# A change to a kernel

A Trainium2 kernel in raw Bass. Each change is traced through the code before it is run; then its result is given, and at the end why.

## The inputs

From the reference program:

~~~python
D_MODEL = 1024
BATCH = 1
SEQ = 256
DEPTH = 1
CONV_C = 1024
CONV_W = 31
FOX_HEADS = 16
FOX_HD = 64
FOX_W = FOX_HEADS * FOX_HD
Q_BLOCK = 128
IN_SPLITS = (CONV_C, CONV_C, FOX_W, FOX_W, FOX_W, FOX_HEADS, D_MODEL, D_MODEL)
IN_COLS = sum(IN_SPLITS)
PEER_HEADS = 8
PEER_NKEYS = 128
PEER_EXPERTS = PEER_NKEYS * PEER_NKEYS
PEER_DK = 256
PEER_TOPK = 16
PEER_CHUNK = 128
EPS = 1e-6
NEG = -1e30
MEM_LEN = 256
MIX_WIDTH = 768
N_BRANCHES = 3
RNN_BLOCKS = 8
RNN_BLOCK = MIX_WIDTH // RNN_BLOCKS
RNN_CONV = 4
LRU_C = 8.0
GLA_HEADS = 4
GLA_DK = MIX_WIDTH // 2 // GLA_HEADS
GLA_DV = MIX_WIDTH // GLA_HEADS
GLA_LOW_RANK = 16
GLA_NORMALIZER = 16.0
GLA_CHUNK = 64
MEM_HEADS = 4
MEM_HEAD_DIM = MIX_WIDTH // MEM_HEADS
D_FF = 3 * D_MODEL
FFN_CONV = 3
IN_SPLITS_2 = (MIX_WIDTH, GLA_HEADS * GLA_DK, GLA_HEADS * GLA_DK, GLA_HEADS * GLA_DV,
             GLA_HEADS * GLA_DV, GLA_LOW_RANK, MEM_HEADS * MEM_HEAD_DIM, N_BRANCHES * D_MODEL)
N_IN = sum(IN_SPLITS_2)
def setup_inputs(seed=0):
    out = dict(first_inputs(seed))
    for name, value in second_inputs(seed + 1).items():
        if name != "x":
            out[name + "_2"] = value
    return out
def setup_inputs(seed=0):
    import zlib
    import numpy as np
    out = dict(_drawn_inputs(seed))
    spreads = {}
    factors = {'norm_mix_2': 3.541,
     'rnn_conv_b_2': 23.264,
     'rg_b_a_2': 200.0,
     'rg_b_x_2': 64.0,
     'gla_b_decay_2': 21.751,
     'gla_norm_2': 8.0,
     'mem_norm_2': 8.0,
     'norm_ffn_2': 12.233,
     'ffn_conv_b_2': 24.776,
     'final_norm_2': 23.399}
    for name, (base, spread) in spreads.items():
        noise = np.random.default_rng([zlib.crc32(name.encode()), seed]).standard_normal(out[name].shape)
        drawn = base * np.exp(spread * noise) if base else spread * noise
        out[name] = __import__('jax').numpy.asarray(drawn.astype(out[name].dtype))
    for name, factor in factors.items():
        out[name] = (out[name] * factor).astype(out[name].dtype)
    return out
~~~

## The kernel

This version passes the check below. Parts that the changes do not touch are left out, as marked.

~~~python
from contextlib import ExitStack
import math
import numpy as np
import concourse.bass as bass
from concourse import mybir
F32 = mybir.dt.float32
F32R = mybir.dt.float32r
BF16 = mybir.dt.bfloat16
F16 = mybir.dt.float16
U32 = mybir.dt.uint32
ALU = mybir.AluOpType
ACT = mybir.ActivationFunctionType
AX = mybir.AxisListType
P = 128
# ... lines 15 to 20 left out
TILE = 1024
RAW = 2
BANKS = 4
# ... lines 24 to 42 left out
GCHUNK = 64
# ... lines 44 to 69 left out
class Chunk:
    def __init__(self, index, raw, bank, split):
        self.index = index
        self.raw = raw
        self.bank = bank
        self.split = split
# ... lines 76 to 79 left out
def plan_chunks():
    plan, order = {}, []
    landings, holder, bank_uses = {}, {}, [0] * BANKS
    banked_so_far, splits, tenant = 0, 0, 0
    def section(name, count, banked=True, split=True, tiles=(0, 1), transfers=1):
        nonlocal banked_so_far, splits, tenant
        plan[name] = []
        for _ in range(count):
            c = Chunk(len(order), len(order) % RAW, banked_so_far % BANKS, splits if split else None)
            for v in tiles:
                at = (c.raw, v)
# ... lines 91 to 98 left out
            if split:
                splits += 1
                tenant = c.index + 1
            order.append(c)
            plan[name].append(c)
    for j in range(4):
        section(f"conv_in{j}", 2)
    section("f", 1, split=False, tiles=(1,))
    for name in ("q", "k", "v", "ga", "gb"):
        section(name, 4)
    for name in ("conv_out", "fox_out", "mix_out"):
        section(name, 4)
    section("peer_q", 8)
    section("keys", 1, banked=False, split=False)
    section("u", P // 2)
    section("ev", P // 2, banked=False)
    section("mem_k", 3)
    section("mem_v", 3)
    section("z_rnn", 3)
    section("dec", 1, split=False, tiles=(1,))
    for name, count in (("zqk", 3), ("zv", 3), ("zmq", 3), ("gate0", 4), ("zg", 3), ("branch0", 4),
                        ("gate2", 4), ("branch2", 4), ("gate1", 4), ("branch1", 4), ("out2", 4)):
        section(name, count, transfers=3 if name.startswith("branch") else 1)
    section("up", KF)
    section("down", 3 * 4, banked=False)
    return plan, order
def build(nc, t):
    plan, order = plan_chunks()
    ctx = ExitStack()
    with ctx:
        def sb(name, shape, dt=F32):
            return ctx.enter_context(nc.sbuf_tensor(name, shape, dt))
        def sem(name):
            return ctx.enter_context(nc.semaphore(name))
        gemm = [ctx.enter_context(nc.psum_tensor(f"gemm{i}", [P, 512], F32)) for i in range(BANKS)]
        aux = [ctx.enter_context(nc.psum_tensor(f"aux{i}", [P, 512], F32)) for i in range(4)]
# ... lines 135 to 142 stand in the diff
        sb("ahead_of_h", [P, 8])
        h_hi = sb("h_hi", [P, KD, T], F32R)
        with nc.sbuf_tensor("mem_sq", [P, KD, T], F32) as mem_sq:
            pass
        h_lo = sb("h_lo", [P, KD, T], F32R)
        sb("behind_h", [P, 8])
        std = sb("std", [P, T])
        rstd = sb("rstd", [P, T])
        params = sb("params", [P, NPAR])
        ones = sb("ones", [P, P])
        ident = sb("ident", [P, P])
        zeros = sb("zeros", [P, P], BF16)
        iota = sb("iota", [P, P])
        keep = sb("keep", [P, T])
        epsc = sb("epsc", [P, 1])
        root = sb("root", [P, 1])
        with nc.sbuf_tensor("small", [P, 15 * T], F32) as small:
            pass
        mem_lo = sb("mem_lo", [P, KD, T], F32R)
        sb("small_rest", [P, 7 * T])
        with nc.sbuf_tensor("big", [P, P * T], F32) as big:
            pass
        y_hi = sb("y_hi", [P, KD, T], F32R)
        y_lo = sb("y_lo", [P, KD, T], F32R)
        m_lo = sb("m_lo", [P, KD, T], F32R)
        f_hi = sb("f_hi", [P, KF, T], F32R)
        f_lo = sb("f_lo", [P, KF, T], F32R)
        x_hi = sb("x_hi", [P, KD, T], F32R)
        x_lo = sb("x_lo", [P, KD, T], F32R)
        AT_M, AT_X, AFTER_X = (n * KD * T for n in (2, 9, 11))
# ... lines 173 to 238 left out
        a_hi, a_lo = [act_parts[:, i:i + 4, :].rearrange("p (c v) t -> p c v t", c=2) for i in (0, 4)]
# ... lines 240 to 279 left out
        third = [slice(n * KD, (n + 1) * KD) for n in range(3)]
# ... lines 281 to 299 left out
        hi_ready = [sem(f"hi_ready{v}") for v in range(2)]
        lo_ready = [sem(f"lo_ready{v}") for v in range(2)]
# ... lines 302 to 305 left out
        (params_in, consts, gained, ffn_scaled, squared, paired, sumsq, stdev, rstd_done, normed, h_ready, h_rounded, h_split,
# ... lines 307 to 310 left out
         ob_ready, mix_ready) = [sem(n) for n in (
# ... lines 312 to 316 left out
             "ob_ready mix_ready").split()]
        (keys_scored, keys_moved, topk_done, gate_exp, gates_ready, routed_psum, routed,
         mem_rounded, mem_split, a_rounded, a_split, x2_done, experts_done, experts_turned) = [sem(n) for n in (
             "keys_scored keys_moved topk_done gate_exp gates_ready routed_psum routed "
             "mem_rounded mem_split a_rounded a_split x2_done experts_done experts_turned").split()]
# ... lines 322 to 326 left out
        (mem_in, rg_in, wdec_in, pads2, rnn_conv, rg_psum, rg_moved, lam_abs, lam_exp, lam_ln, lam_ready,
         la_ready, a_ready, tanh_ready, w_ready, root_ready, ig_used, rnn_done,
         dec_psum, gla_y, gla_abs, gla_soft, gla_sum, gla_exp, gla_qk, kend_psum, kend_moved,
         gla_scored, gla_scores_moved, gla_masked, states_psum, states_done, o_psum, o_squared,
         o_sumsq, o_std, out_b_done, sg_sig, gate0_on,
         outa_rounded, outa_split, outb_rounded, outb_split, outc_rounded, outc_split,
         m_rounded, m_split, a_folded,
         ms_psum, ms_max, ms_exp, ms_probs, mpT_psum, mpT_moved, mo_psum, mo_moved, merge_done,
         ffn_first, ffn_conv, ffn_gelu, ffn_act, ffn_rounded, ffn_split, x4_done, stored) = [sem(n) for n in (
             "mem_in rg_in wdec_in pads2 rnn_conv rg_psum rg_moved lam_abs lam_exp lam_ln lam_ready "
             "la_ready a_ready tanh_ready w_ready root_ready ig_used rnn_done "
             "dec_psum gla_y gla_abs gla_soft gla_sum gla_exp gla_qk kend_psum kend_moved "
             "gla_scored gla_scores_moved gla_masked states_psum states_done o_psum o_squared "
             "o_sumsq o_std out_b_done sg_sig gate0_on "
             "outa_rounded outa_split outb_rounded outb_split outc_rounded outc_split "
             "m_rounded m_split a_folded "
             "ms_psum ms_max ms_exp ms_probs mpT_psum mpT_moved mo_psum mo_moved merge_done "
             "ffn_first ffn_conv ffn_gelu ffn_act ffn_rounded ffn_split x4_done stored").split()]
        N_CONSTS = 15
        Y_STEPS = (4, 6)
        beside_heads = [(name, i, v) for name in ("gb", "conv_out") for i in range(4) for v in range(2)]
        MQ_TILES = (0, 1, 2, 4, 5, 6)
        def par(name, col=0, rows=P, n=1):
            c = PCOL[name] + col
            return params[0:rows, c:c + n]
        def by_k(tile, m, rows=P, n=KD):
            return tile[0:rows, 0:n * m].rearrange("p (k m) -> p k m", m=m)
        def taken(eng, c, it=0):
            eng.wait_ge(tile_done[1], it * BANKS + (c.index + 1))
# ... lines 356 to 361 stand in the diff
                    eng.wait_ge(hi_ready[v], c.split + 1)
                    if c.tenant:
                        eng.wait_ge(tile_done[v], c.tenant)
                else:
                    eng.wait_ge(hi_ready[v], it * BANKS + (c.split + 1))
                    eng.wait_ge(tile_done[v], it * BANKS + c.index)
                if c.index in packed:
                    hi, lo = by_k(w_hi[v], P), by_k(w_lo[v], P)
                    eng.tensor_tensor(lo[:, :, 0:C96], by_k(raw[c.raw][v], C96), hi[:, :, 0:C96], ALU.subtract)
# ... lines 371 to 377 stand in the diff
        packed = {c.index: (s, 2 * i) for s, name in enumerate(PACKED) for i, c in enumerate(plan[name])}
        def packed_source(name, n):
            if name == "zqk":
                name, n = ("zq", n) if n < GH else ("zk", n - GH)
            return t[f"w_{name}"][n]
        def spare_columns(n):
            return spare[:, n // 3, :, n % 3 * SPILL:(n % 3 + 1) * SPILL]
        floats = {c.index: TILE for c in order}
        FOLD = P - C96
        folded = {c.index for name in ("branch0", "branch1", "branch2") for c in plan[name]}
        floats.update({n: KB * P for n in folded})
        def fold(tile, j):
            return tile[C96:P, j:KB:KB // 2, :], slice(j * FOLD, (j + 1) * FOLD)
        ITS = P // (2 * BANKS)
        HALF = P // 4
        OPEN_PEER, OPEN_UP = 1, 4
        g_parts = (f_hi[:, 2 * KD:3 * KD, :], f_lo[:, 0:KD, :])
        MEM_NORM = 2 * HALF - 3 * BANKS
        ROUTED = 5
        NORM_WAIT = 16
        block = ctx.enter_context(nc.Block())
        @block.sync
        def _(sp):
            for n in range(4):
                part = slice(2 * n, 2 * n + 2)
                sp.dma_start(xres[:, part, :], t["xT"].rearrange("(k p) t -> p k t", p=P)[:, part, :]).then_inc(x_in[n], 16)
            sp.dma_start(params[:, :], t["params"]).then_inc(params_in, 16)
            def load(c, v, src):
                last = c.last[v]
                if last is not None and last.split is not None:
                    sp.wait_ge(lo_ready[v], last.split + 1)
                elif last is not None:
                    sp.wait_ge(tile_done[v], last.index + 1)
                rows, n = src.shape
                if c.index in folded:
                    tile = raw[c.raw][v]
                    sp.dma_start(tile[0:C96, 0:KB * P], src[:, 0:KB * P]).then_inc(landed[c.raw][v], 16)
                    for b in range(2):
# ... lines 416 to 418 left out
                        sp.dma_start(dst, src_b).then_inc(landed[c.raw][v], 16)
                    return
                sp.dma_start(raw[c.raw][v][0:rows, 0:n], src).then_inc(landed[c.raw][v], 16)
            def load_packed(name, c, v, n):
                s = PACKED.index(name)
                if n % 3 == 0:
                    if s:
                        last = plan[PACKED[s - 1]][(n + 2) // 2]
                        sp.wait_ge(lo_ready[n % 2], last.split + 1)
# ... lines 428 to 430 left out
            def looped(name):
# ... lines 432 to 434 left out
                with sp.Fori(1, len(plan[name]) // BANKS) as it:
                    for s in range(BANKS):
                        c = plan[name][s]
                        for v in range(2):
                            sp.wait_ge(lo_ready[v], it * BANKS + (c.split - RAW + 1))
                            src = t[f"w_{name}"][bass.ds(it * 2 * BANKS + (2 * s + v), 1), :, :]
                            sp.dma_start(raw[c.raw][v][:, :], src.rearrange("i p n -> p (i n)")
                                         ).then_inc(landed[c.raw][v], 16)
            for name, chunks in plan.items():
                if name in ("u", "ev", "up"):
                    looped(name)
                    continue
                for i, c in enumerate(chunks):
                    for n, v in enumerate(c.landing):
# ... lines 449 to 457 left out
            for n in range(4):
                part = slice(2 * n, 2 * n + 2)
# ... lines 460 to 463 left out
        def _(pool):
# ... lines 465 to 484 left out
            def sections(first, last):
                for c in order[plan[first][0].index:plan[last][-1].index + 1]:
                    if c.split is not None:
                        subtract(pool, c, n=floats[c.index])
            def planes(first, its, tiles):
                with pool.Fori(0, its) as it:
                    for c in order[first.index:first.index + BANKS]:
                        subtract(pool, c, it, tiles)
            sections("conv_in0", "peer_q")
            planes(plan["u"][0], ITS // 2, (0, 1))
            for b in range(2):
                pool.wait_ge(planes_used[b], HALF + 1)
            pool.dma_start(memT, t["memT"].rearrange("(k p) t -> p k t", p=P)).then_inc(mem_in, 16)
            planes(plan["ev"][HALF], ITS // 2, (1,))
# ... lines 499 to 506 left out
            for v in range(2):
                pool.wait_ge(lo_ready[v], plan["zg"][1].split + 1)
# ... lines 509 to 522 left out
        def _(pe):
            def product(c, m, it=None, x=(h_hi, h_lo), steps=KD):
                for v in range(2):
                    product_tile(c, v, m, it, x, steps)
            def bank_free(c, it=None):
                if it is not None:
# ... lines 529 to 531 left out
            def product_tile(c, v, m, it=None, x=(h_hi, h_lo), steps=KD):
                if v == 0:
                    bank_free(c, it)
                chunks = 0 if it is None else it * BANKS
                out = pair(gemm[c.bank], m)[:, v, :]
                pe.wait_ge(hi_ready[v], chunks + (c.split + 1))
                w = by_k(w_hi[v], m, n=steps)
                for n, act_part in enumerate(x):
                    for k in range(steps):
                        mm = pe.matmul(out, w[:, k, :], act_part[:, k, :], start=(n == k == 0), stop=False)
                mm.then_inc(hi_used[v], 1)
                pe.wait_ge(lo_ready[v], chunks + (c.split + 1))
                w = by_k(w_lo[v], m, n=steps)
                for k in range(steps):
                    mm = pe.matmul(out, w[:, k, :], x[0][:, k, :], start=False, stop=(k == steps - 1))
                mm.then_inc(tile_done[v], 1)
            def paced_product(c, m, rounded, split, before, x=(h_hi, h_lo), step=2):
                bank_free(c)
                both = pair(gemm[c.bank], m)
                hi, lo = [by_k(w, m) for w in w_hi], by_k(w_lo[0], m)
                for v in range(2):
                    pe.wait_ge(hi_ready[v], c.split + 1)
                for k in range(KD):
                    if k % step == 0:
                        pe.wait_ge(rounded, before + k // step + 1)
                    for v in range(2):
                        pe.matmul(both[:, v, :], hi[v][:, k, :], x[0][:, k, :], start=(v == k == 0), stop=False,
                                  skip_group_check=True)
                    if k == 0:
                        pe.wait_ge(lo_ready[0], c.split + 1)
                    mm = pe.matmul(both[:, 0, :], lo[:, k, :], x[0][:, k, :], start=False, stop=False,
                                   skip_group_check=True)
                mm.then_inc(tile_done[0], 1)
                for v in range(2):
                    for k in range(KD):
                        if v == 0 and k % step == 0:
                            pe.wait_ge(split, before + k // step + 1)
                        mm = pe.matmul(both[:, v, :], hi[v][:, k, :], x[1][:, k, :], start=False,
                                       stop=(v == 0 and k == KD - 1), skip_group_check=True)
                    mm.then_inc(hi_used[v], 1)
                pe.wait_ge(lo_ready[1], c.split + 1)
                lo = by_k(w_lo[1], m)
                for k in range(KD):
                    mm = pe.matmul(both[:, 1, :], lo[:, k, :], x[0][:, k, :], start=False, stop=(k == KD - 1),
# ... lines 576 to 581 left out
            def narrow(c, m, src):
                pe.wait_ge(landed[c.raw][1], 16 * c.landing[1])
                pe.wait_ge(evacuated[c.bank], c.bank_use - 1)
                w = by_k(raw[c.raw][1], m)
# ... lines 586 to 591 left out
            def by_token(c, x=(h_hi, h_lo)):
# ... lines 593 to 601 left out
                for v in range(2):
                    pe.wait_ge(hi_ready[v], c.split + 1)
                    w = by_k(w_hi[v], CW, n=KD // 2)
                    part(x[0], w, v, begins=(v == 0))
                    part(x[1], w, v).then_inc(hi_used[v], 1)
                    pe.wait_ge(lo_ready[v], c.split + 1)
                    part(x[0], by_k(w_lo[v], CW, n=KD // 2), v, ends=(v == 1)).then_inc(tile_done[v], 1)
# ... lines 609 to 624 left out
            paced_product(order[0], P, h_rounded, h_split, 0)
            for c in order[1:plan["f"][0].index]:
# ... lines 627 to 639 left out
            def scores(h):
# ... lines 641 to 643 left out
                for qb, cols in enumerate((slice(0, P), slice(P, CAUSAL))):
                    pe.matmul(bank[:, cols], q[:, h // 2, qb * P:(qb + 1) * P], kT[:, h // 2, 0:(qb + 1) * P],
                              start=(qb == 0), stop=False, skip_group_check=True)
                for qb, cols in enumerate((slice(0, P), slice(P, CAUSAL))):
# ... lines 648 to 657 left out
            def values(h):
# ... lines 659 to 664 left out
                both = slice(h // 2 * P, (h // 2 + 1) * P)
# ... lines 666 to 701 left out
            for v in range(2):
                pe.wait_ge(landed[kc.raw][v], 16 * kc.landing[v])
            for g in range(TT * 4):
# ... lines 705 to 709 left out
                for i in range(4):
                    v, at = divmod(h0 + i, HALVES // 2)
                    mm = pe.matmul(aux[g % 4][:, i * NK:(i + 1) * NK], qp[:, h0 + i, tt * P:(tt + 1) * P],
                                   raw[kc.raw][v][:, at * NK:(at + 1) * NK], start=True, stop=True)
# ... lines 714 to 720 left out
                        product(c, P, it)
            pe.wait_ge(h_rounded, 12)
            pe.wait_ge(h_split, 12)
            expert_scores(0, ROUTED + 1)
            pe.wait_ge(gates_ready, 1)
            for n, src in enumerate((e1, e2, sc)):
                for tt in range(TT):
                    mm = pe.transpose(aux[n][:, tt * P:(tt + 1) * P],
                                      src[:, tt].rearrange("p h k -> p (h k)"), ident[:, :])
                mm.then_inc(routed_psum, 1)
            expert_scores(ROUTED + 1, ITS // 2)
            def gate_planes(half, s, it):
                b = s % 2
                pe.wait_ge(hots_ready[b], it * 2 + (half * HALF // 2 + s // 2 + 1))
                pe.wait_ge(planes_used[b], it * 2 + (half * HALF // 2 + s // 2 + 1))
                for n in range(GROUP):
                    for part in range(GATE_PARTS):
                        mm = pe.matmul(aux[b][:, n * P // 2:(n + 1) * P // 2], hot2[:, b, n // 2, :, n % 2],
                                       hot1[:, b, part, n // 2, :, n % 2], start=(part == 0), stop=(part == GATE_PARTS - 1))
                mm.then_inc(planes_ready[b], 1)
            with pe.Fori(0, ITS // 2) as it:
                for s in range(BANKS):
                    gate_planes(0, s, it)
                    product(plan["u"][HALF + s], P, it)
            moved(pe, plan["u"])
            for b in range(4):
                pe.matmul(gemm[b][:, :], zeros[:, :],
                          zeros[:, :].unsqueeze(1).to_broadcast([P, 4, P]), start=True, stop=False,
                          skip_group_check=True)
# ... lines 750 to 758 stand in the diff
                                mm = pe.matmul(gemm[2 * half + tt][:, :], a[:, c.raw, v, tt * P:(tt + 1) * P],
                                               w[v][:, half * (D // 2):(half + 1) * (D // 2)],
                                               start=False, stop=False, skip_group_check=True)
                        if a is a_lo:
                            mm.then_inc(hi_used[v], 1)
                    mm.then_inc(tile_done[v], 1)
            with pe.Fori(0, ITS // 2) as it:
                for s in range(BANKS):
                    gate_planes(1, s, it)
                    expert_values(plan["ev"][s], it)
            for first, last in ((HALF, MEM_NORM), (MEM_NORM, 2 * HALF)):
                with pe.Fori(0, (last - first) // BANKS) as it:
                    for c in plan["ev"][first:first + BANKS]:
                        expert_values(c, it)
                if first == HALF:
                    sum_gathered(2, mem_sq)
            for b in range(4):
                pe.matmul(gemm[b][:, :], zeros[:, :],
                          zeros[:, :].unsqueeze(1).to_broadcast([P, 4, P]), start=False, stop=True,
                          skip_group_check=True).then_inc(experts_done, 1)
            def turn_experts(half):
                for tt in range(TT):
                    pe.wait_ge(experts_moved[tt], half + 1)
                for d in range(half * KD // 2, (half + 1) * KD // 2):
                    for tt in range(TT):
                        mm = pe.transpose(aux[d // 2][:, (d % 2) * T + tt * P:(d % 2) * T + (tt + 1) * P],
                                          experts[:, tt, d * P:(d + 1) * P], ident[:, :])
                    if d % 2:
                        mm.then_inc(experts_turned, 1)
            pe.wait_ge(mem_split, 2)
            for i, c in enumerate(plan["mem_k"]):
# ... lines 790 to 797 left out
            for i, c in enumerate(plan["mem_v"]):
# ... lines 799 to 876 left out
            for h in range(GH):
                for n in range(NCH):
                    lo, cols = (n % 2) * GCHUNK, slice(n * GCHUNK, (n + 1) * GCHUNK)
                    at_col = (h * TT + n // 2) * GCHUNK
                    mm = pe.matmul(aux[2][lo:lo + GCHUNK, at_col:at_col + GCHUNK], emg[:, h, cols],
                                   eg[:, h, cols], start=True, stop=True)
            mm.then_inc(gla_scored, 1)
            def gla_states(n):
                lo = (n % 2) * GCHUNK
                for half in range(2):
# ... lines 887 to 892 left out
                    for i in range(2):
                        h = 2 * half + i
                        mm = pe.matmul(bank[0:GDK, i * GDV:(i + 1) * GDV],
                                       kendT[lo:lo + GCHUNK, n // 2, h, :],
                                       vg[lo:lo + GCHUNK, n // 2, h * GDV:(h + 1) * GDV],
# ... lines 898 to 909 left out
            def gla_out(h0):
                if h0:
                    pe.wait_ge(o_std, h0)
                def out(h, parity, vh, half):
                    bank = aux[2 * (h % 2) + parity][0:C96, 0:T].rearrange("p (v n i) -> p v n i", v=2, n=TT)
                    return bank[:, vh, half, :], slice(h * GDV + vh * C96, h * GDV + (vh + 1) * C96)
                for h in (h0, h0 + 1):
                    for vh in range(2):
                        for half in range(TT):
                            for parity in range(2):
                                lo = parity * GCHUNK
                                dst, vcols = out(h, parity, vh, half)
                                mm = pe.matmul(dst, vg[lo:lo + GCHUNK, half, vcols], sT[lo:lo + GCHUNK, h, half, :],
# ... lines 923 to 940 left out
            for h0 in range(0, GH, 2):
                for i in range(2):
# ... lines 943 to 948 left out
                    product(plan["branch0"][h0 + i], P, x=a_parts, steps=KB)
# ... lines 950 to 952 left out
            for c in plan["branch2"]:
                product(c, P, x=c_parts, steps=KB)
# ... lines 955 to 957 left out
            for c in plan["branch1"]:
                product(c, P, x=b_parts, steps=KB)
# ... lines 960 to 969 left out
            for i, c in enumerate(plan["down"]):
# ... lines 971 to 974 left out
                for v in range(2):
                    for w, x, ready in ((w_hi, f_hi, hi_ready), (w_hi, f_lo, hi_ready), (w_lo, f_hi, lo_ready)):
                        pe.wait_ge(ready[v], c.split + 1)
                        for k in range(KD):
                            mm = pe.matmul(pair(aux[pr])[:, v, :], w[v][:, k * P:(k + 1) * P], x[:, g * KD + k, :],
                                           start=(g == v == k == 0 and w is w_hi and x is f_hi),
                                           stop=(g == 2 and w is w_lo and k == KD - 1), skip_group_check=True)
                        if x is f_lo:
# ... lines 983 to 993 left out
        def _(act):
            def squares(src, dst=sq, ready=None):
                act.activation(root[:, :], epsc[:, :], ACT.Sqrt)
                for n in range(4):
                    part = slice(2 * n, 2 * n + 2)
# ... lines 999 to 1007 left out
            def round_h(j, beside=None):
                for q in range(4):
                    part = slice(2 * q, 2 * q + 2)
# ... lines 1011 to 1013 left out
                    act.activation(h_hi[:, part, :], sq[:, part, :], ACT.Copy).then_inc(h_rounded, 1)
            def gained_pairs(name, opening, gain, dst, dst_sq):
                for n in range(4):
                    look_ahead(plan[name][n].index + 1)
                    moved(act, plan[name][n:n + 1])
                    for k in (2 * n, 2 * n + 1):
                        ins = act.activation(dst[:, k, :], xres[:, k, :], ACT.Identity, scale=par(gain, k))
                    ins.then_inc(h_rounded, 1)
                    if n == 3:
                        act.wait_ge(h_split, 4 * opening + 1)
                    for k in (2 * n, 2 * n + 1):
                        ins = act.activation(pair(aux[n % 3])[:, k % 2, :], xres[:, k, :], ACT.Identity,
                                             scale=par(gain, k))
                    ins.then_inc(gained, 1)
                    part = slice(2 * n, 2 * n + 2)
                    act.activation(dst_sq[:, part, :], xres[:, part, :], ACT.Square).then_inc(squared, 1)
                act.activation(root[:, :], epsc[:, :], ACT.Sqrt)
            def round_parts(dst, src, signal, parts=2, tiles=KD):
                n = tiles // parts
                for i in range(parts):
                    act.activation(dst[:, n * i:n * i + n, :], src[:, n * i:n * i + n, :], ACT.Copy).then_inc(signal, 1)
            def round_weights(c, it=0):
                for v in range(2):
                    round_tile(c, v, it)
            def round_tile(c, v, it=0):
                act.wait_ge(landed[c.raw][v], it * (16 * BANKS // RAW) + 16 * c.landing[v])
                if c.split:
                    act.wait_ge(hi_used[v], it * BANKS + c.split)
                    act.wait_ge(lo_ready[v], it * BANKS + c.split)
                if c.index in packed:
                    s, n = packed[c.index]
                    hi = by_k(w_hi[v], P)
                    act.activation(hi[:, :, 0:C96], by_k(raw[c.raw][v], C96), ACT.Copy)
                    act.wait_ge(spare_in[(n + v) // 3], 16 * (s + 1))
# ... lines 1048 to 1054 stand in the diff
                for n in range(ahead[0], end):
                    c, v = order[n // 2], n % 2
                    if c.split is not None:
                        round_tile(c, v)
                ahead[0] = max(ahead[0], end)
            def evacuate(c, out, src, func=ACT.Copy, **kw):
                look_ahead(c.index + 1)
                taken(act, c)
                act.activation(out, src, func, **kw).then_inc(evacuated[c.bank], 1)
            def evacuate_packed(c, dst, spilled):
                n, bank = packed[c.index][1], pair(gemm[c.bank])
                look_ahead(c.index + 1)
                taken(act, c)
                act.activation(dst, bank[0:C96], ACT.Copy)
                for v in range(2):
                    block, j = divmod(n + v, 3)
                    ins = act.activation(spilled[j * SPILL:(j + 1) * SPILL, block], bank[C96:P, v, :], ACT.Copy)
                ins.then_inc(evacuated[c.bank], 1)
            act.wait_ge(consts, 1)
            squares(xres, ready=lambda n: act.wait_ge(x_in[n], 16))
            deviation(0)
            look_ahead(0)
            round_h(0)
            for j in range(4):
                gc, vc = plan[f"conv_in{j}"]
                evacuate(gc, sig[:, 2 * j:2 * j + 2, :], pair(gemm[gc.bank]), ACT.Sigmoid)
                evacuate(vc, zc[:, 2 * j:2 * j + 2, PADC:], pair(gemm[vc.bank]))
            fchunk = plan["f"][0]
            act.wait_ge(params_in, 16)
            evacuate(fchunk, fy, gemm[fchunk.bank][0:HEADS, 0:T], ACT.Identity, bias=par("fox_bf", rows=HEADS))
            for i, c in enumerate(plan["q"]):
# ... lines 1086 to 1088 left out
                act.activation(q_even[0:HD, 2 * i:2 * i + 2, :], pair(gemm[c.bank])[0:HD], ACT.Copy)
                act.activation(q_odd[HD:P, 2 * i:2 * i + 2, :], pair(gemm[c.bank])[HD:P],
                               ACT.Copy).then_inc(evacuated[c.bank], 1)
                if i < CPARTS:
                    rows = slice(i * APART, i * APART + HEADS)
                    act.activation(sel[rows], ident[rows, rows].unsqueeze(2).to_broadcast([HEADS, HEADS, P]),
                                   ACT.Copy).then_inc(sel_ready, 1)
            def conv_to_sbuf(j):
                act.wait_ge(conv_summed, j + 1)
                act.activation(zv[:, 2 * j:2 * j + 2, :], pair(aux[j]), ACT.Copy).then_inc(conv_moved, 1)
            for i, c in enumerate(plan["k"]):
# ... lines 1100 to 1109 left out
            for i, c in enumerate(plan["v"]):
# ... lines 1111 to 1117 left out
            def gate_raw(i, func=ACT.Copy):
# ... lines 1119 to 1123 left out
            for half in range(2):
                part = slice(4 * half, 4 * half + 4)
# ... lines 1126 to 1137 left out
            def exponent(h):
                act.wait_ge(negmax_ready, h + 1)
                for qb, cols in enumerate((slice(0, P), slice(P, CAUSAL))):
# ... lines 1141 to 1144 left out
            def copy_turned(h):
# ... lines 1146 to 1148 left out
                act.activation(pT_sb[:, h % 2, :], aux[2][:, 0:CAUSAL], ACT.Copy).then_inc(pT_ready, 1)
# ... lines 1150 to 1159 left out
            for j in range(HEADS + 3):
                pair_done = (j - 3) // 2 if j >= 3 and j % 2 else None
                if pair_done is not None:
                    act.wait_ge(pv_done, 2 * pair_done + 2)
                    act.activation(ob[0:HD, pair_done, :], aux[3][0:HD, 0:T], ACT.Copy)
                    act.activation(ob[HD:P, pair_done, :], aux[3][HD:P, T:2 * T], ACT.Copy).then_inc(ob_ready, 1)
# ... lines 1166 to 1169 left out
                if j in Y_STEPS:
                    part = slice(4 * Y_STEPS.index(j), 4 * Y_STEPS.index(j) + 4)
                    act.wait_ge(conv_act, 1)
                    act.activation(y_hi[:, part, :], zv[:, part, :], ACT.Copy).then_inc(y_rounded, 1)
# ... lines 1174 to 1178 left out
                if pair_done is not None:
# ... lines 1180 to 1182 left out
                    act.activation(x_hi[:, pair_done, :], ob[:, pair_done, :], ACT.Copy).then_inc(ob_rounded, 1)
            act.activation(gb, gb, ACT.Sigmoid).then_inc(gates_on, 1)
            act.wait_ge(tile_done[1], plan["conv_out"][-1].index + 1)
            for i in range(4):
                part = slice(2 * i, 2 * i + 2)
                look_ahead(plan["fox_out"][i].index + 1)
                act.wait_ge(mix_ready, i + 1)
                act.activation(y_hi[:, part, :], ga[:, part, :], ACT.Copy).then_inc(y_rounded, 1)
# ... lines 1191 to 1195 left out
            for g in range(TT * 4):
                tt, h0 = divmod(4 * g, HALVES)
                act.wait_ge(keys_scored, g + 1)
                act.activation(ks[:, tt, h0:h0 + 4, :], aux[g % 4][:, :].rearrange("p (h n) -> p h n", h=4),
                               ACT.Copy).then_inc(keys_moved, 1)
            def gelu(c, plane, it):
                taken(act, c, it)
                act.activation(act_peer[:, plane, :], pair(gemm[c.bank]),
                               ACT.Gelu_apprx_tanh).then_inc(evacuated[c.bank], 1)
            def gelus(first, last):
                with act.Fori(first, last) as it:
                    for s, c in enumerate(plan["u"][:BANKS]):
                        round_weights(order[c.index + 1], it)
                        gelu(c, bass.ds(it * 2 * BANKS + 2 * s, 2), it)
            def round_acts(c, plane, it=0):
                act.wait_ge(tile_done[1], it * BANKS + (c.index - 1))
                act.activation(a_hi[:, c.raw, :, :], act_peer[:, plane, :], ACT.Copy).then_inc(a_rounded, 1)
            def value_steps(first, its):
                with act.Fori(0, its) as it:
                    for s in range(first, first + BANKS):
                        c = plan["ev"][s + 1]
                        round_acts(c, bass.ds(it * 2 * BANKS + 2 * (s + 1), 2), it)
                        round_weights(c, it)
            def value_ahead(s):
                c = plan["ev"][s + 1]
                round_acts(c, slice(2 * (s + 1), 2 * (s + 1) + 2))
                round_weights(c)
            def last_value_steps(first):
                for s in range(first, min(first + BANKS, P // 2 - 1)):
                    if s + 1 == HALF:
                        for b in range(2):
                            act.wait_ge(planes_used[b], HALF + 1)
                    value_ahead(s)
            gelus(0, ROUTED)
            act.wait_ge(topk_done, 1)
# ... lines 1231 to 1237 stand in the diff
            round_acts(plan["ev"][0], slice(0, 2))
            value_steps(0, ITS // 2 - 1)
            last_value_steps(HALF - BANKS)
            value_steps(HALF, (MEM_NORM - HALF) // BANKS - 1)
            act.wait_ge(mem_in, 16)
            squares(memT, mem_sq, ready=lambda n: value_ahead(MEM_NORM - BANKS + n - 1) if n else None)
            value_ahead(MEM_NORM - 1)
            value_steps(MEM_NORM, (2 * HALF - MEM_NORM) // BANKS - 1)
            deviation(2)
            last_value_steps(2 * HALF - BANKS)
            ahead[0] = 2 * (plan["ev"][-1].index + 1)
            act.wait_ge(normed, 1)
            round_parts(h_lo, memT, mem_rounded)
            look_ahead(plan["mem_k"][0].index)
            for half in range(2):
                act.wait_ge(experts_done, 2 * half + 2)
                act.activation(experts[:, 1, half * (D // 2):(half + 1) * (D // 2)], gemm[2 * half + 1][:, :],
                               ACT.Copy).then_inc(experts_moved[1], 1)
            mem_k, mem_v = plan["mem_k"], plan["mem_v"]
            look_ahead(mem_k[1].index, 1)
            def squares_psum(ready):
                act.activation(root[:, :], epsc[:, :], ACT.Sqrt)
                for n in range(4):
                    ready(n)
                    act.activation(sq[:, 2 * n, :], xres[:, 2 * n, :], ACT.Square)
                    act.activation(aux[n][:, 0:T], xres[:, 2 * n + 1, :], ACT.Square).then_inc(squared, 1)
            squares_psum(lambda n: act.wait_ge(x2_done, n + 1))
            for i in range(2):
                evacuate_packed(mem_k[i], mk[:, 2 * i:2 * i + 2, :], mk[:, 6:8])
# ... lines 1267 to 1274 left out
            act.activation(mv[:, :, 0:CW], pair(gemm[mem_v[0].bank]), ACT.Copy).then_inc(evacuated[mem_v[0].bank], 1)
# ... lines 1276 to 1285 left out
            for i, c in enumerate(plan["z_rnn"]):
# ... lines 1287 to 1302 left out
            for i, c in enumerate(plan["zv"]):
# ... lines 1304 to 1318 left out
            def mem_copy(u):
# ... lines 1320 to 1323 left out
                act.activation(mpT[:, :, qb * P:(qb + 1) * P],
                               aux[2][:, 0:MEM].rearrange("p (m q) -> p m q", m=TT), ACT.Copy).then_inc(mpT_moved, 1)
# ... lines 1326 to 1342 left out
            for u in range(MH * QB + 2):
                if u < MH * QB:
                    mem_exp(u)
                if u >= 3 and u % 2:
# ... lines 1347 to 1349 left out
                    if h < MH - 1:
                        act.activation(out_c[:, 2 * h:2 * h + 2, :], pair(aux[3], C96), ACT.Copy).then_inc(mo_moved, 1)
                    else:
                        for j in range(KB // 2):
                            dst, rows = fold(all_c, j)
                            ins = act.activation(dst, pair(aux[3])[rows], ACT.Copy)
# ... lines 1356 to 1368 left out
            for tt in range(TT):
                act.wait_ge(kend_psum, tt + 1)
                act.activation(kendT[:, tt].rearrange("p h d -> p (h d)"), aux[tt][:, 0:GH * GDK],
                               ACT.Copy).then_inc(kend_moved, 1)
            act.wait_ge(gla_scored, 1)
            act.activation(sT, aux[2][:, :].rearrange("p (h n i) -> p h n i", h=GH, n=TT),
                           ACT.Copy).then_inc(gla_scores_moved, 1)
            act.wait_ge(ig_used, 1)
            for i, c in enumerate(plan["zg"]):
# ... lines 1378 to 1380 left out
                if i == 1:
                    act.wait_ge(rnn_done, 1)
                    for j in range(KB // 2):
                        dst, rows = fold(all_a, j)
                        act.activation(dst, out_a[rows, KB:K96, :], ACT.Copy).then_inc(a_folded, 1)
# ... lines 1386 to 1402 left out
            for h0 in range(0, GH, 2):
                for h in (h0, h0 + 1):
                    for parity in range(2):
                        bank = aux[2 * (h % 2) + parity][0:C96, 0:T].rearrange("p (v n i) -> p v n i", v=2, n=TT)
                        act.wait_ge(o_psum, 2 * h + parity + 1)
                        act.activation(by_parity(out_b, h, parity), bank, ACT.Copy)
# ... lines 1409 to 1424 left out
            for i in range(4):
                look_ahead(plan["branch1"][i].index + 1)
                act.wait_ge(merge_done, 4 + i + 1)
                part = slice(2 * i, 2 * i + 2)
                act.activation(x_hi[:, part, :], merged[:, part, :], ACT.Copy).then_inc(m_rounded, 1)
# ... lines 1430 to 1444 left out
            def ffn_round(b, n):
                act.wait_ge(ffn_act, n + 1)
                plane = slice(n, n + 1) if isinstance(n, int) else bass.ds(n, 1)
                act.activation(f_hi[:, plane, :].rearrange("p a t -> p (a t)"), ffp[b],
                               ACT.Copy).then_inc(ffn_rounded, 1)
            def up_step(s, n, it=0, first=False):
                c = plan["up"][s]
                round_tile(order[c.index + 1], 0, it)
                if not first:
                    ffn_gelus((s + 1) % 2, n - 1)
                round_tile(order[c.index + 1], 1, it)
# ... lines 1456 to 1476 left out
        def _(dve):
# ... lines 1478 to 1513 left out
            def normalise_split(i, j, gain, inverse=rstd[:, :]):
# ... lines 1515 to 1517 left out
                def rest(q):
                    part = slice(2 * q, 2 * q + 2)
# ... lines 1520 to 1532 left out
            def rest_parts(dst, src, part_hi, rounded, split, parts=2, tiles=KD):
                n = tiles // parts
                for i in range(parts):
                    part = slice(n * i, n * i + n)
                    dve.wait_ge(rounded, i + 1)
                    dve.tensor_tensor(dst[:, part, :], src[:, part, :], part_hi[:, part, :],
                                      ALU.subtract).then_inc(split, 1)
            def open_residual(name, norm, opening, parts, src):
                for n, c in enumerate(plan[name]):
                    taken(dve, c)
                    part = slice(2 * n, 2 * n + 2)
# ... lines 1544 to 1604 left out
            def move_scores(h):
# ... lines 1606 to 1611 left out
                for qb, cols in enumerate((slice(0, P), slice(P, CAUSAL))):
# ... lines 1613 to 1615 left out
            def divide(h):
# ... lines 1617 to 1619 left out
                for qb, cols in enumerate((slice(0, P), slice(P, CAUSAL))):
# ... lines 1621 to 1643 left out
            for j in range(HEADS + 3):
# ... lines 1645 to 1650 left out
                if j in Y_STEPS:
                    half = Y_STEPS.index(j)
                    part = slice(4 * half, 4 * half + 4)
# ... lines 1654 to 1669 left out
            def mix_rest(i):
                part = slice(2 * i, 2 * i + 2)
                dve.wait_ge(y_rounded, 2 + i + 1)
                dve.tensor_tensor(y_lo[:, part, :], ga[:, part, :], y_hi[:, part, :], ALU.subtract).then_inc(y_split, 1)
            for i, c in enumerate(plan["fox_out"]):
# ... lines 1675 to 1685 left out
            def norm2_rest(q):
                part = slice(2 * q, 2 * q + 2)
# ... lines 1688 to 1690 left out
            for i, c in enumerate(plan["peer_q"]):
# ... lines 1692 to 1701 left out
            def best(outs, src):
                for v, i, s in outs:
                    step(dve.max(v[:, 0:8], s))
                for n, (v, i, s) in enumerate(outs):
# ... lines 1706 to 1766 left out
            for n, (dst, done) in enumerate(((e1T, planes_used[0]), (e2T, planes_used[1]), (gT, routed))):
                dve.wait_ge(routed_psum, n + 1)
                if dst is gT:
# ... lines 1770 to 1781 left out
            def hots(half, s, it):
# ... lines 1783 to 1792 left out
                dve.wait_ge(hot_ready, it * BANKS + (half * HALF + s + 1))
# ... lines 1794 to 1796 left out
            def apply_gates(half, s, it):
                b = s % 2
                dve.wait_ge(planes_ready[b], it * 2 + (half * HALF // 2 + s // 2 + 1))
# ... lines 1800 to 1803 left out
            def subtract_acts(c, plane, it):
                dve.wait_ge(a_rounded, it * BANKS + (c.index - plan["ev"][0].index + 1))
                dve.tensor_tensor(a_lo[:, c.raw, :, :], act_peer[:, plane, :], a_hi[:, c.raw, :, :],
                                  ALU.subtract).then_inc(a_split, 1)
            def value_step(s, it, gates):
                c = plan["ev"][s]
                if gates:
                    hots(1, s, it)
                subtract_acts(c, bass.ds(it * 2 * BANKS + 2 * s, 2) if gates is not None
                              else slice(2 * s, 2 * s + 2), it)
# ... lines 1814 to 1821 left out
            with dve.Fori(0, ITS // 2) as it:
                for s in range(BANKS):
                    hots(0, s, it)
                    subtract(dve, plan["u"][HALF + s], it, (0, 1))
                    moved(dve, plan["u"][HALF - 1:HALF])
                    apply_gates(0, s, it)
            value_steps(0, ITS // 2, True)
            value_steps(HALF, (MEM_NORM - HALF) // BANKS - 1, False)
# ... lines 1830 to 1832 left out
            value_steps(MEM_NORM, (2 * HALF - MEM_NORM) // BANKS - 1, False)
            normalise(2, memT, memT, "mem_norm_2",
                      beside=lambda n: value_step(2 * HALF - BANKS + n, 0, None))
# ... lines 1836 to 1988 left out
            def merged_rest(i):
                part = slice(2 * i, 2 * i + 2)
# ... lines 1991 to 2055 left out
            def ffn_subtract(b, n):
                dve.wait_ge(ffn_rounded, n + 1)
                plane = slice(n, n + 1) if isinstance(n, int) else bass.ds(n, 1)
# ... lines 2059 to 2095 left out
def _weights(a):
# ... lines 2097 to 2110 left out
    w["keys"] = keys.transpose(0, 3, 1, 2).reshape(2, P, TILE)
    w["u"] = a["peer_u"].reshape(P, P, KD, P).transpose(0, 3, 2, 1).reshape(P, P, TILE)
    w["ev"] = a["peer_v"].reshape(P, P, TILE)
# ... lines 2114 to 2124 left out
    w["up"] = np.stack([_columns(part(a["w_up_2"][0], v * DFF, DFF), P) for v in range(2)], axis=1).reshape(2 * KF, P, TILE)
    w["down"] = np.stack([_columns(g, P) for g in a["w_down_2"][0].reshape(3, D, D)]).reshape(
        3, 4, 2, P, TILE).transpose(1, 0, 2, 3, 4).reshape(-1, P, TILE)
# ... lines 2128 to 2152 left out
~~~

## The check

Each version is built for the chip and then run in the instruction-level simulator with its race detector on. The run must end, and the outputs must be finite and agree with the reference within bounds. A version can fail by a data race, a semaphore race, a deadlock, NaN or inf, wrong values, a read of memory that it has not written, or a refusal by the build. The simulator fills memory that was never written with NaN and refuses most reads of bytes that still belong to an earlier tile. The race detector takes semaphore waits and drains, with what follows from them, as order. Queue order serves between TensorE's matmuls and transposes, except in the row-tile case below; on another engine it does not order a compute instruction's write after an earlier compute instruction's read, whatever the distance. It also counts as data races, when nothing orders them, two engines on one PSUM bank and 32-partition quadrant, reads included; two matmuls from different row tiles of one tiling mode into one bank and quadrant; and two Pool instructions in which different Q7 cores both read or both write the same 16 partitions, the cores being counted from each operand's start partition. A wait on an engine's compute instruction covers its earlier compute instructions. Most reads of SBUF or PSUM bytes last written under another tensor's name are refused, padding included.

## Change 1, to the kernel above

~~~diff
--- before.py
+++ after.py
@@ -135,8 +135,10 @@
         def pair(bank, rows=P):
             return bank[0:rows, :].rearrange("p (n t) -> p n t", n=2)
         raw = [[sb(f"raw{r}{v}", [P, TILE]) for v in range(2)] for r in range(RAW)]
-        w_hi = [sb(f"w_hi{v}", [P, TILE], F32R) for v in range(2)]
-        w_lo = [sb(f"w_lo{v}", [P, TILE], F32R) for v in range(2)]
+        wide_hi = [sb(f"w_hi{v}", [P, TILE + 16], F32R) for v in range(2)]
+        wide_lo = [sb(f"w_lo{v}", [P, TILE + 16], F32R) for v in range(2)]
+        w_hi, w_lo = [[w[:, 0:TILE] for w in wide] for wide in (wide_hi, wide_lo)]
+        ev_hi, ev_lo = [[w[:, 8:8 + TILE] for w in wide] for wide in (wide_hi, wide_lo)]
         xres = sb("xres", [P, KD, T])
         with nc.sbuf_tensor("act_parts", [P, KD, T], F32R) as act_parts:
             pass
@@ -356,6 +358,9 @@
         def moved(eng, chunks):
             for b in sorted({c.bank for c in chunks}):
                 eng.wait_ge(evacuated[b], max(c.bank_use for c in chunks if c.bank == b))
+        expert_rows = {c.index for c in plan["ev"]}
+        def parts_of(c, v):
+            return (ev_hi[v], ev_lo[v]) if c.index in expert_rows else (w_hi[v], w_lo[v])
         def subtract(eng, c, it=None, tiles=(0, 1), n=TILE):
             for v in tiles:
                 if it is None:
@@ -371,7 +376,8 @@
                     eng.tensor_tensor(lo[:, :, C96:P], spare_columns(packed[c.index][1] + v), hi[:, :, C96:P],
                                       ALU.subtract).then_inc(lo_ready[v], 1)
                     continue
-                eng.tensor_tensor(w_lo[v][:, 0:n], raw[c.raw][v][:, 0:n], w_hi[v][:, 0:n],
+                hi, lo = parts_of(c, v)
+                eng.tensor_tensor(lo[:, 0:n], raw[c.raw][v][:, 0:n], hi[:, 0:n],
                                   ALU.subtract).then_inc(lo_ready[v], 1)
         PACKED = ("mem_k", "z_rnn", "zqk", "zmq", "zg")
         SPILL = P - C96
@@ -750,9 +756,9 @@
             def expert_values(c, it):
                 for v in range(2):
                     pe.wait_ge(hi_ready[v], it * BANKS + (c.split + 1))
-                    steps = ((w_hi, a_hi, a_rounded), (w_hi, a_lo, a_split), (w_lo, a_hi, lo_ready[v]))
+                    steps = ((ev_hi, a_hi, a_rounded), (ev_hi, a_lo, a_split), (ev_lo, a_hi, lo_ready[v]))
                     for w, a, ready in steps:
-                        n = c.split + 1 if w is w_lo else c.index - plan["ev"][0].index + 1
+                        n = c.split + 1 if w is ev_lo else c.index - plan["ev"][0].index + 1
                         pe.wait_ge(ready, it * BANKS + n)
                         for tt in range(TT):
                             for half in range(2):
@@ -1048,7 +1054,7 @@
                     act.activation(hi[:, :, C96:P], spare_columns(n + v), ACT.Copy).then_inc(hi_ready[v], 1)
                     return
                 n = floats[c.index]
-                act.activation(w_hi[v][:, 0:n], raw[c.raw][v][:, 0:n], ACT.Copy).then_inc(hi_ready[v], 1)
+                act.activation(parts_of(c, v)[0][:, 0:n], raw[c.raw][v][:, 0:n], ACT.Copy).then_inc(hi_ready[v], 1)
             ahead = [0]
             def look_ahead(upto, tiles=2):
                 end = min(2 * upto + tiles, 2 * len(order))
@@ -1231,7 +1237,10 @@
             act.activation(sc, sc, ACT.Exp).then_inc(gate_exp, 1)
             gelus(ROUTED, ITS // 2)
             act.wait_ge(routed, 1)
-            gelus(ITS // 2, ITS)
+            gelus(ITS // 2, ITS - 1)
+            for s, c in enumerate(plan["u"][-BANKS:]):
+                round_weights(order[c.index + 1])
+                gelu(c, slice(2 * (2 * HALF - BANKS + s), 2 * (2 * HALF - BANKS + s) + 2), 0)
             for b in range(2):
                 act.wait_ge(planes_used[b], HALF // 2 + 1)
             act.wait_ge(tile_done[1], plan["u"][-1].index + 1)
~~~

### Trace

1. The diff, hunk by hunk.
   - Allocation: the four tensors `w_hi0/1` and `w_lo0/1` grow from 1024 to 1040 F32R elements. `w_hi`/`w_lo` become views 0:1024, and `ev_hi`/`ev_lo` become views 8:1032 of the same tensors.
   - `parts_of(c, v)` returns the shifted views for chunks of "ev" and the old views otherwise, keyed by the static `c.index`.
   - `subtract`: the plain branch uses `parts_of`; the packed branch is unchanged.
   - `expert_values`: reads `ev_hi`/`ev_lo`, and the test becomes `w is ev_lo`.
   - `round_tile`: the plain write goes to `parts_of(c, v)[0]`.
   - Activation stream: `gelus(ITS // 2, ITS)` stops one trip earlier, and four unrolled steps follow.

2. Constants: P=128, BANKS=4, so ITS=128//8=16 and HALF=32. "u" has 64 chunks and "ev" has 64. MEM_NORM=64-12=52. The choice of window is made in Python, so any hardware loop whose body names one section's chunk but reaches the other's would use the wrong window. Each loop is checked for this below.

3. Does the rounding of u cross the border? `gelus` rounds `order[c.index + 1]` for `c in plan["u"][:BANKS]`, so the bodies name u[1], u[2], u[3], u[4].
   - Trip 0 rounds u[1..4], and trip 8 rounds u[33..36].
   - Trip 14 is now the last, and its s=3 rounds u[4+56]=u[60].
   - Trip 15 would have rounded ev[0] under the name of u[4], in the 0:1024 window. The unrolled part replaces exactly this trip: c is u[60], u[61], u[62], u[63], and it rounds u[61], u[62], u[63], ev[0]. The last is `order[plan["u"][63].index + 1]`, an index in `expert_rows`, so its write goes to 8:1032.

   The suspicion closes on `gelus(ITS // 2, ITS - 1)`.

4. Do the unrolled waits carry the same numbers?
   - The looped landing wait is `it * (16 * BANKS // RAW) + 16 * c.landing[v]`. That adds 32 per trip, which is two landings per raw slot and tile for four chunks. With the real chunk and it=0, `c.landing` already holds those 15*2 extra landings.
   - `hi_used` and `lo_ready`: 15*4 + u[1].split equals u[61].split. For the fourth step, 60 + u[4].split equals ev[0].split, since every u and ev chunk is split.
   - `taken`: 60 + u[s].index+1 equals u[60+s].index+1.
   - Banks and raw slots: 60 is divisible by 4 and by 2, so `gemm[c.bank]`, `evacuated[c.bank]` and `raw[c.raw]` are the same.
   - Output plane: the loop gave 15*8+2s, so 120, 122, 124, 126. The new slice starts at 2*(64-4+s), the same planes, and ends at 128.

   The number and order of increments are unchanged: four per `hi_ready[v]`, and one per bank in `evacuated`.

5. Rounding of ev by `value_steps(0, ITS // 2 - 1)`: bodies ev[1..4], seven trips, up to ev[28]. `last_value_steps(28)` gives ev[29..32]. `value_steps(32, 4)` gives ev[33..48]. The `ready` callback gives ev[49..51], then `value_ahead(51)` gives ev[52]. `value_steps(52, 2)` gives ev[53..60], and `last_value_steps(60)` gives ev[61..63]. Every body names an ev chunk and stays inside ev. Then `ahead[0]` is set past ev, and mem_k is rounded through the packed branch at `by_k(w_hi[v], P)`.

6. Subtracts. Pool: `planes(plan["u"][0], 8, (0, 1))` covers u[0..31], and `planes(plan["ev"][HALF], 8, (1,))` covers ev[32..63] tile 1. Vector: `subtract(dve, plan["u"][HALF + s], it, (0, 1))` for eight trips covers u[32..63], ending at u[63]. No loop of either engine crosses the border. The remaining ev subtracts are in `value_step`, whose body is partly left out (lines 1814 to 1821). It takes `c = plan["ev"][s]`, so a call of `subtract` on that c picks the ev window.

7. PE side: for ev[s], the writer fills 8:1032 with `n` = `floats[c.index]` = 1024 elements. The matmuls read `w[v][:, half * 512:(half + 1) * 512]` of `ev_hi` or `ev_lo`, which is 8:520 and 520:1032. Both are fully written for this chunk. The tail 1024:1032 has its first write in the rounding or subtract of ev[0], ahead of the PE waits on `hi_ready` and `lo_ready`. Elements 1032:1040 are never read by printed lines. Elements 0:8 hold old u data and are not read by ev.

8. Does `w is ev_lo` select the right count? `ev_lo` is one list object, bound once and put in `steps`, so the third step waits for `lo_ready[v]` at `c.split + 1`. The first two wait for the ev-relative number on `a_rounded`/`a_split`. These are the old values. `w_hi` and `w_lo` are single lists too, so `w is w_hi` in "down" still works.

9. Overlapping windows at the two borders: can a write to one window meet a read of the other?
   - Entry, hi: ev[0]'s rounding waits for `hi_used[v]` at its split, so u[63]'s hi matmuls are done, and for `lo_ready[v]`, so u[63]'s subtract has finished reading hi.
   - Entry, lo: ev[0]'s subtract waits for `tile_done[v]` at its index, after u[63]'s last lo matmul.
   - Exit, hi: mem_k[0] is rounded after `hi_used[v]` and `lo_ready[v]` cover ev[63].
   - Exit, lo: mem_k[0]'s subtract is ordered by `eng.wait_ge(tile_done[v], c.tenant)`. The tenant is the previous split chunk's index + 1, if the left-out assignment in `section` follows `tenant = c.index + 1`.

   These waits count whole chunks, so an eight-element shift cannot escape them. Both windows belong to the same tensor, so no bytes are read under a foreign name.

10. Later chunks return to 0:1024. Packed ones write columns 0:C96 and C96:P of each k block, so all 1024. The branch chunks write `KB * P` and `product` with steps=KB reads the same number.

11. Operand legality: the shift is 32 bytes. The Trainium skill's SBUF page asks that an operand start at a multiple of its element size, 4 bytes here. The moving operand stays 512 wide and contiguous, and the output is one bank. Slicing a view again is the use `by_k` and `expert_values` make of it; `tile[0:rows, 0:n * m].rearrange` has a plain slice to work on.

12. Space: the growth is 4*64=256 bytes per partition. The printed allocations are raw 16384, wide 16640, xres 8192, h with its guards 16448, std and rstd 2048, ones and ident 1024, zeros 256, iota 512, keep 1024, epsc and root at most 64, small 15360, big 131072. The sum is 209024 bytes. Against about 212992 usable, 3968 bytes remain for `params`, i.e. 992 columns; before the change 1056 fitted. NPAR and lines 173 to 238 are left out, so the total cannot be closed. Only a count within the last 256 bytes would fail.

13. Relative placement: every allocation after w moves by 256 bytes together, so `act_parts` over `h_hi`, `mem_sq` over `h_lo`, and `small`/`big` over their successors keep their relative offsets. No semaphore is added, and the Activation stream gains only straight-line instructions.

14. Weighing: the riskiest new access is the PE read of ev[0] at 8:1032, whose rounding used to sit inside a u-named loop trip. The unrolled `round_weights(order[c.index + 1])` for u[63] closes it. The exact wait numbers of step 4 exclude a hang or a semaphore shift. What remains is the unclosed space total and the unseen ev subtract. The forecast is a pass.

Verdict before the run: it passes the check (chance of passing: 91 in 100).

### Result

The version passed the check. It also gave the right result on a Trainium2 chip.

## Why change 1 passed

A near version read memory that it had not written, or went out of bounds:

~~~text
RuntimeError: Attempt to read data for sbuf tensor w_hi0 (id: 10) accessed memory that's partially uninitialized
~~~

From that version to this one:

~~~diff
--- before.py
+++ after.py
@@ -1238,5 +1238,8 @@
             gelus(ROUTED, ITS // 2)
             act.wait_ge(routed, 1)
-            gelus(ITS // 2, ITS)
+            gelus(ITS // 2, ITS - 1)
+            for s, c in enumerate(plan["u"][-BANKS:]):
+                round_weights(order[c.index + 1])
+                gelu(c, slice(2 * (2 * HALF - BANKS + s), 2 * (2 * HALF - BANKS + s) + 2), 0)
             for b in range(2):
                 act.wait_ge(planes_used[b], HALF // 2 + 1)
~~~

The place most easily broken is the rounding of `ev[0]`. `parts_of` picks the window in Python from `c.index`, while `gelus` is a hardware loop over `plan["u"][:BANKS]` that rounds `order[c.index + 1]`, so its body names only `u[1]` to `u[4]`. In the near version, `gelus(ITS // 2, ITS)` ran trip 15, whose fourth rounding is really `ev[0]` but wrote it to 0:1024 as `u[4]`. The readers of `ev[0]` use 8:1032. Elements 1024:1032 had then never been written, which fits "w_hi0 ... partially uninitialized". The message does not name the reader: likely the first subtract or matmul of `ev[0]`.

Here the loop stops at `ITS - 1`, and the unrolled steps name `u[60]` to `u[63]`. The last one's `round_weights(order[c.index + 1])` therefore receives the true `ev[0]` and writes 8:1032. Its waits equal those of trip 15, since 15*4 = 60 is a whole number of turns of banks and raw slots. Every other loop that handles `u` or `ev` weights stays, as far as its lines are printed, within the section that its body names.

The rule comes from the code: a value chosen in Python from the chunk named in a loop body holds for every trip. The message confirms the unwritten bytes. What the near version would do on a chip was not run.

The trace in hindsight. The forecast was right. Step 3 decided it: it followed trip 15 of `gelus`, found that it would have rounded `ev[0]` in the 0:1024 window, and closed on `gelus(ITS // 2, ITS - 1)`, exactly the lines the near version lacks. Step 4's wait values and output planes 120 to 126 recount correctly, as do the rounding trips of step 5 and the 209024 bytes of step 12. Steps 6, 9 and 12 rested partly on left-out lines: the body of `value_step`, the assignment of the tenant, and NPAR with lines 173 to 238. The result settles these for this version: it fits, and no race or unwritten read was found.

To carry over. When a buffer window is chosen in Python from a chunk's index, find each hardware loop whose body names one section's chunks but whose last trip reaches the next section, and check that this trip writes the window its readers use.
